# A change to a kernel

A Trainium2 kernel in raw Bass. Each change is traced through the code before it is run; then its result is given, and at the end why.

## The inputs

From the reference program:

~~~python
D_MODEL = 1024
BATCH = 1
SEQ = 512
DEPTH = 2
A_HEADS = 8
A_HEAD_DIM = 64
IDX_HEADS = 8
IDX_DIM = 64
TOPK_MAX = 256
B_HEADS = 8
Q_RANK = 256
KV_RANK = 128
NOPE_DIM = 64
ROPE_DIM = 32
V_DIM = 64
ROPE_THETA = 10000.0
NUM_BUCKETS = 32
MAX_DISTANCE = 128
D_FF = 2816
CONV_WIDTH = 3
Q_BLOCK = 128
LN_EPS = 1e-5
RMS_EPS = 1e-6
DEEPNORM_ALPHA = (2 * DEPTH) ** 0.25
DEEPNORM_BETA = (8 * DEPTH) ** -0.25
A_WIDTH = A_HEADS * A_HEAD_DIM
B_WIDTH = B_HEADS * V_DIM
SPLIT_SIZES = (A_WIDTH, A_WIDTH, A_WIDTH, IDX_HEADS * IDX_DIM, IDX_DIM, IDX_HEADS,
               Q_RANK, KV_RANK, ROPE_DIM, D_MODEL, D_MODEL)
IN_WIDTH = sum(SPLIT_SIZES)
CHUNK = 64
N_A_LAYERS = DEPTH // 2
N_B_LAYERS = DEPTH - N_A_LAYERS
RET_HEADS = 8
RET_QK_DIM = D_MODEL // RET_HEADS
RET_V_DIM = 2 * RET_QK_DIM
RET_QK_WIDTH = RET_HEADS * RET_QK_DIM
RET_WIDTH = RET_HEADS * RET_V_DIM
RET_IN_WIDTH = 2 * RET_QK_WIDTH + 2 * RET_WIDTH
DIFF_HEADS = 8
DIFF_V_DIM = 2 * DIFF_HEAD_DIM
EPS = 1e-6
def setup_inputs(seed=0):
    out = dict(first_inputs(seed))
    for name, value in second_inputs(seed + 1).items():
        if name != "x":
            out[name + "_2"] = value
    return out
def setup_inputs(seed=0):
    import zlib
    import numpy as np
    out = dict(_drawn_inputs(seed))
    spreads = {}
    factors = {'rel_bias': 8.0,
     'b_ada': 4.835,
     'q_norm_g': 8.0,
     'kv_norm_g': 8.0,
     'conv_b': 8.0,
     'kv_norm_2': 3.154,
     'lam_q2_2': 25.488,
     'lam_k2_2': 200.0,
     'sub_norm_b_2': 119.314,
     'lam_k1_2': 4.104}
    for name, (base, spread) in spreads.items():
        noise = np.random.default_rng([zlib.crc32(name.encode()), seed]).standard_normal(out[name].shape)
        drawn = base * np.exp(spread * noise) if base else spread * noise
        out[name] = jnp.asarray(drawn.astype(out[name].dtype))
    for name, factor in factors.items():
        out[name] = (out[name] * factor).astype(out[name].dtype)
    return out
~~~

## The kernel

This version passes the check below. Parts that the changes do not touch are left out, as marked.

~~~python
import math
from contextlib import ExitStack
import numpy as np
import concourse.bass as bass
from concourse import mybir
fp32 = mybir.dt.float32
fp32r = mybir.dt.float32r
bf16 = mybir.dt.bfloat16
i32 = mybir.dt.int32
ALU = mybir.AluOpType
ACT = mybir.ActivationFunctionType
P = 128
D = 1024
S = 512
DEPTH = 2
KD = D // P
NB = S // P
H = 8
HD = 64
# ... lines 20 to 22 left out
TOPK = 128
# ... lines 24 to 29 left out
SLOT = 2048
GSLOT = 11 * P
KB = 1024
SLOT_IDX, SLOT_GA, SLOT_UQ, SLOT_UKV, SLOT_GB, SLOT_QK, SLOT_VA, SLOT_BR, SLOT_OUT, SLOT_UP, SLOT_DOWN, SLOTS = (
# ... lines 34 to 44 left out
C_ID, C_ONE, C_MEAN, C_TRI, C_THR, C_INV, C_SGN, C_LNE, C_RMSE, C_SEL, C_HALF, NC = (
# ... lines 46 to 85 left out
def build(nc, a):
    ctx = ExitStack()
    with ctx:
# ... lines 89 to 107 left out
        rope = keep("rope", 2 * S)
# ... lines 109 to 122 left out
        ident, ones, mean_w = ck[:, C_ID:C_ID + P], ck[:, C_ONE:C_ONE + P], ck[:, C_MEAN:C_MEAN + P]
        causal = ck[:, C_TRI:C_TRI + 512]
        ln_eps, rms_eps = ck[:, C_LNE:C_LNE + 1], ck[:, C_RMSE:C_RMSE + 1]
        gates = sb("gates", [P, 16, S], 109 * KB)
        iq = sb("iq", [P, 4, S], 141 * KB)
        ik2 = sb("ik2", [P, S], 149 * KB)
        c_sq = [sb(f"c_sq{i}", [P, S], (151 + 2 * i) * KB) for i in range(3)]
        kr_raw = sb("kr_raw", [P, S], 157 * KB)
        kr_swap = sb("kr_swap", [P, S], 159 * KB)
        iw_row = sb("iw_row", [H, S], 161 * KB)
# ... lines 133 to 166 left out
        ada_mid = [sb(f"ada_mid{i}", [P, SLOT], (163 + 8 * i) * KB) for i in range(2)]
        ada_late = [sb(f"ada_late{i}", [P, SLOT], (64 + 8 * i) * KB) for i in range(2)]
        ada_acc = [sb("ada_acc_early", [P, 8, 512], 125 * KB), sb("ada_acc_late", [P, 4, 512], 80 * KB)]
# ... lines 170 to 211 left out
        banks = [ctx.enter_context(nc.psum_tensor(f"bank{i}", [P, 512], fp32)) for i in range(8)]
# ... lines 213 to 218 left out
        tile_done = sem("tile_done")
        tile_evac = sem("tile_evac")
# ... lines 221 to 223 left out
        ada_used = sem("ada_used")
        ada_step = sem("ada_step")
# ... lines 226 to 240 left out
        kr_ready = sem("kr_ready")
        kr_swapped = sem("kr_swapped")
        kr_turned = sem("kr_turned")
        kr_stored = sem("kr_stored")
        iw_ready = sem("iw_ready")
        iw_done = sem("iw_done")
        c_sqd = sem("c_sqd")
        c_ssq = sem("c_ssq")
        c_stdd = sem("c_stdd")
# ... lines 250 to 321 left out
        def tdone(l, t):
            return TILE_PRE + l * TILES + t + 1
# ... lines 324 to 328 left out
        NU = len(units)
# ... lines 330 to 337 left out
        PAIRS = [(i, p) for i in range(1, NB) for p in range(H // 2)]
        NI = 2 * len(PAIRS)
# ... lines 340 to 344 left out
        BESIDE_TILE, BESIDE_LAST = (TILE_BRB, TILE_GB, TILE_GA, TILE2_G2), (3, KD - 1, KD - 1, KD - 1)
# ... lines 346 to 350 left out
        def _(sp):
# ... lines 352 to 360 left out
            def ada(k, ring):
                sp.wait_ge(ada_used, k - 1)
                sp.dma_start(ring[k % 2][:, :], a["w_ada"][k]).then_inc(ada_full[k % 2], 16)
            def weights(l, m, src):
                n = slot_no(l, m)
                if n >= 2:
                    sp.wait_ge(w_ready, n - 1)
                sp.dma_start(w_raw[n % 2][:, 0:src.shape[-1]], src).then_inc(w_full[n % 2], 16)
            def weights_loop(l, m, count, src, at):
                with sp.Fori(0, count // 2) as it:
                    for s in range(2):
                        sp.wait_ge(w_ready, it * 2 + (slot_no(l, m) + s - 1))
                        cols = src.shape[-1]
                        sp.dma_start(w_raw[(slot_no(l, m) + s) % 2][:, 0:cols],
                                     src[bass.ds(it * 2 + (at + s), 1), :, :].rearrange("o p n -> p (o n)")
                                     ).then_inc(w_full[(slot_no(l, m) + s) % 2], 16)
            for m in range(2):
                weights(0, m, a["w_stream"][0, m])
            for i in range(NB):
                n = (i + 1) * P
                with sp.Fori(0, 2) as it:
                    for q in range(4):
                        G = i * 8 + q
                        sp.wait_ge(bias_out, it * 4 + (G + 3))
                        sp.dma_start(bias_dram[:, bass.ds(it * 64 + G * 16, 16), 0:n], stage[q][:, 0:n]
# ... lines 386 to 388 left out
            for l in range(DEPTH):
                ws = a["w_stream"][l]
                k = 24 * l + 8
# ... lines 392 to 398 stand in the diff
                                sp.wait_ge(tile_done, tdone(l, -1))
                        ada(k, ada_mid)
                        k += 1
                    if m == 5:
                        sp.wait_ge(kr_ready, l + 1)
                        for r in (64, 80):
                            sp.dma_start(kr_swap[r:r + 16, :], kr_raw[144 - r:160 - r, :]).then_inc(kr_swapped, 16)
                sp.wait_ge(kr_turned, l + 1)
                sp.wait_ge(ada_used, 2 * (12 * l + 12))
                for h in range(H):
                    sp.dma_start(km[64:96, h, :], rope[0:32, 0:S]).then_inc(kr_stored, 16)
                for m in range(SLOT_GB + 1, SLOT_BR):
                    weights(l, m, ws[m - 1])
                for u, (i, h) in enumerate(units):
# ... lines 413 to 418 left out
                    else:
                        sp.wait_ge(logit, U - 3)
# ... lines 421 to 429 stand in the diff
                        for s in range(2):
                            weights(l, SLOT_DOWN + 2 * f + s, a["w_down"][l, 2 * f + s])
# ... lines 432 to 436 left out
            ws = a["w_stream2"]
            tab = a["consts2"]
            weights(2, 0, ws[0])
            weights(2, 1, ws[1])
            sp.wait_ge(std_done, 2 * DEPTH)
            sp.dma_start(rope[:, :], tab[:, D_RC:D_DC]).then_inc(tab_loaded, 16)
# ... lines 443 to 446 left out
            weights_loop(2, 2, SLOT2_OUTA, ws, 2)
# ... lines 448 to 451 left out
            sp.dma_start(rope[:, :], tab[:, D_DC:D_SW1]).then_inc(tab_loaded, 16)
            sp.dma_start(mean_w, tab[:, D_SW2:D_BLK]).then_inc(tab_loaded, 16)
            sp.dma_start(causal, tab[:, D_BLK:D_DEC]).then_inc(tab_loaded, 16)
            weights_loop(2, SLOT2_OUTA + 2, SLOTS2 - SLOT2_OUTA - 2, ws, SLOT2_OUTA + 2)
# ... lines 456 to 460 left out
        def _(pool):
            def lo_parts(r, cols):
                for at in range(0, cols, 512):
                    part = slice(at, min(at + 512, cols))
                    ins = nc.gpsimd.tensor_tensor(w_lo[r][:, part], w_raw[r][:, part], w_hi[r][:, part].bitcast(fp32),
# ... lines 466 to 470 left out
            def lo_loop(first, count, cols):
                with pool.Fori(0, count // 2) as it:
# ... lines 473 to 484 left out
            for k in range(8):
                if k >= 2:
                    pool.wait_ge(ada_used, k - 1)
# ... lines 488 to 525 left out
        def _(pe):
# ... lines 527 to 553 left out
            def ada_group(first, halves, late, bank):
                pe.wait_ge(ada_used, 2 * (first + halves))
# ... lines 556 to 563 left out
            def bias_units(i, it):
                n = (i + 1) * P
                for q in range(4):
                    G = i * 8 + q
# ... lines 568 to 586 left out
            def attention(l, kind):
# ... lines 588 to 595 left out
                for t in range(NU + 6):
# ... lines 597 to 635 left out
                    if kind == 0 and t >= 5 and (t - 5) % H == H - 1:
# ... lines 637 to 640 left out
                        for j in range(4):
                            ins = nc.tensor.transpose(banks[2][:, j * P:(j + 1) * P], O[i % 2][:, j * P:(j + 1) * P],
                                                      ident)
                        ins.then_inc(yt_done, 1)
                    for tt, k in BESIDE[kind][t] if t < len(BESIDE[kind]) else ():
                        if kind == 0:
                            m, cols = SLOT_BR + tt // 4, slice((tt % 4) * 512 + k * P, (tt % 4) * 512 + (k + 1) * P)
                            bank, xh, xl = 3, yb_hi, yb_lo
                        else:
                            m, cols = SLOT_GB + tt // 2, slice((tt % 2) * D + k * P, (tt % 2) * D + (k + 1) * P)
                            bank, xh, xl = 2 + tt % 2, h_hi, h_lo
# ... lines 652 to 654 left out
                        ins = mm3(banks[bank][:, :], split(l, m), cols, xh[:, k, :], xl[:, k, :],
# ... lines 656 to 658 left out
            def stat(w, bank, src, f, first=0):
                return nc.tensor.matmul(banks[bank][:, :], w, src, start=(f == first), stop=(f == KD - 1))
# ... lines 661 to 679 left out
            def first_slot(l, m, t, xh, xl, ready, count, nbanks=4):
# ... lines 681 to 684 left out
                for k in range(KD):
                    pe.wait_ge(ready, count + k + 1)
# ... lines 687 to 689 left out
                        if k == KD - 1:
                            ins.then_inc(tile_done, 1)
            for l in range(DEPTH):
# ... lines 693 to 719 stand in the diff
                        if k == 0:
                            wait_slot(l, m)
                            wait_bank(l, t, 2)
# ... lines 723 to 729 left out
                pe.wait_ge(c_done, 3 * (l + 1))
                w = split(l, SLOT_UQ)
# ... lines 732 to 737 stand in the diff
                        ada_group(12 * l + 4, 8, 0, 7)
                w = split(l, SLOT_UKV)
# ... lines 740 to 751 left out
                for tt in range(8):
# ... lines 753 to 758 left out
                    if tt == 0:
                        pe.wait_ge(o_evac, NU * (A + 1))
                        pe.wait_ge(tile_evac, tdone(l, TILE_QK - 1))
                        for i in range(NB):
                            for j in range(4):
                                ins = nc.tensor.transpose(banks[i][:, j * P:(j + 1) * P], OM[i][:, j * P:(j + 1) * P], ident)
# ... lines 765 to 783 left out
                for f in range(KD):
                    m = SLOT_BR + 2 + f // 4
# ... lines 786 to 789 left out
                first_slot(l, SLOT_OUT, TILE_OUT, m_hi, m_lo, tile_evac, tdone(l, TILE_BRA) - 1, 2)
                norm_stats(l, 0, 1)
                for f in range(2, KD):
                    if f % 2 == 0:
                        wait_slot(l, SLOT_OUT + f // 2)
                    wait_bank(l, TILE_OUT + f, 2)
                    tile(banks[f % 2][:, :], split(l, SLOT_OUT + f // 2), (f % 2) * D, m_hi, m_lo, KD
# ... lines 797 to 859 left out
            def squares(e):
                for f in range(KD):
                    pe.wait_ge(sq_ready, KD * (2 * DEPTH + e) + f + 1)
                    stat(ones, 4, sq[f % 2][:, :], f).then_inc(sq_used, 1)
# ... lines 864 to 913 left out
            stat(ones, 4, sqp[0][:, :], 0).then_inc(sq_used, 1)
# ... lines 915 to 921 left out
            stat(ones, 4, sqp[1][:, :], KD - 1).then_inc(sq_used, 1)
# ... lines 923 to 985 left out
            for f in range(KD):
# ... lines 987 to 995 left out
                if f:
                    pe.wait_ge(sq_ready, e0 + f)
                    stat(ones, 4, sq[(f - 1) % 2][:, :], f - 1).then_inc(sq_used, 1)
            pe.wait_ge(sq_ready, e0 + KD)
            stat(ones, 4, sq[1][:, :], KD - 1).then_inc(sq_used, 1)
        @block.scalar
        def _(act):
# ... lines 1003 to 1008 left out
            def chain(ins):
                nonlocal n_act
                n_act += 1
                ins.then_inc(act_c, 1)
                act.wait_ge(act_c, n_act)
# ... lines 1014 to 1030 left out
            def steps(i, it, q):
                n, G = min(i + 1 + q // 4, NB) * P, i * 8 + q
                act.wait_ge(bias_mm, it * 4 + (G + 1))
                for g in range(2):
                    A_(step_a[q % 4][g][:, 0:n], posf[:, 0:n], ACT.Sign, scale=-1.0,
                       bias=qhalf[:, bass.ds(it * 16 + (4 * G + g), 1)]).then_inc(step_act, 1)
            def out(i, it, q):
# ... lines 1038 to 1040 left out
                A_(stage[q][:, 0:n], banks[4 + q % 2][:, 0:n], ACT.Identity, bias=relc[:, 0:1]).then_inc(bias_out, 1)
# ... lines 1042 to 1065 left out
            def outputs(kind, Ai, i, bank):
                act.wait_ge(yt_done, Ai * NB + i + 1)
                out = h_hi[:, 0:4, i * P:(i + 1) * P] if kind == 0 else yb_hi[:, :, i * P:(i + 1) * P]
                A_(out, bank[:, :].rearrange("p (j q) -> p j q", j=4), ACT.Copy).then_inc(yt_hi, 1)
            def softmax(l, kind):
# ... lines 1071 to 1073 left out
                for t in range(NU + 8):
                    tt = ended(kind, t - 1)
                    if kind == 1 and tt is not None:
                        act.wait_ge(tile_done, tdone(l, TILE_GB + tt))
                        A_(gates[:, KD + tt, :], banks[2 + tt % 2][:, :], ACT.Copy).then_inc(tile_evac, 1)
# ... lines 1079 to 1099 left out
            def norm_tile(l, which, t, f, split_after=None):
# ... lines 1101 to 1106 left out
                evac(l, t + f, ytmp[f % 2][:, :], 2, scale=mod[l][:, gate:gate + 1]).then_inc(tile_evac, 1)
                if f == 4:
                    act.wait_ge(mean_done, k + 1)
                    A_(ln_shift[:, :], banks[4][:, :], ACT.Copy, scale=2.0).then_inc(shift_ready, 1)
# ... lines 1111 to 1119 left out
            def norm_tail(l, which):
                k = 2 * l + which
                act.wait_ge(var_ready, k + 1)
                A_(ln_rstd[:, :], ln_rstd[:, :], ACT.Sqrt, bias=ln_eps).then_inc(std_done, 1)
                g, b = (P_LN1G, P_LN1B) if which == 0 else (P_LN2G, P_LN2B)
                last = k == 2 * DEPTH - 1
                if not last:
                    act.wait_ge(gb_ready, k + 1)
                    for j in range(KD):
# ... lines 1129 to 1131 left out
                        how = dict(bias=ln_gb[:, 8 + j:9 + j], scale=ln_gb[:, j:j + 1])
# ... lines 1133 to 1135 left out
                for f in range(KD):
                    act.wait_ge(zn_ready, k * KD + f + 1)
                    A_(x[:, f, :], x[:, f, :], ACT.Identity, bias=par[l][:, b + f:b + f + 1],
                       scale=par[l][:, g + f:g + f + 1]).then_inc(x_ready, 1)
# ... lines 1140 to 1146 left out
            for l in range(DEPTH):
                if l == 0:
                    for j in range(2, KD):
                        make_h(j)
                    A_(rope[64:128, 0:S], ang[3][64:128, :], ACT.Sin)
                    A_(rope[64:128, S:2 * S], ang[2][64:128, :], ACT.Sin).then_inc(rope_ready, 1)
                for t in range(8):
                    if t < 4:
                        evac(l, t, iq[:, t, :]).then_inc(tile_evac, 1)
                    elif t == 4:
                        act.wait_ge(tile_done, tdone(l, t))
                        A_(ik2[0:64, :], banks[0][0:64, :], ACT.Copy)
                        act.wait_ge(kr_ready, l + 1)
# ... lines 1160 to 1163 left out
                        split_hi(l, SLOT_IDX + t // 2 + 2)
                for j in range(3):
                    act.wait_ge(tile_evac, tdone(l, 5 + j))
# ... lines 1167 to 1175 stand in the diff
                            s_ = banks[4 + 2 * (u % 2) + c][:, 0:n]
# ... lines 1177 to 1185 stand in the diff
                            A_(c_hi[:, j, :], c_raw[:, j, :], ACT.Copy).then_inc(c_hid, 1)
                    if tt is not None and tt % 2:
                        m = SLOT_GA + tt // 2 + 2
# ... lines 1189 to 1194 left out
                act.wait_ge(ada_used, 2 * (12 * l + 12))
                act.wait_ge(kr_turned, l + 1)
# ... lines 1197 to 1204 left out
                for tt in range(8):
                    A_(gates[:, KD + tt, :], gates[:, KD + tt, :], ACT.Sigmoid).then_inc(sig_ready, 1)
                    act.wait_ge(tile_done, tdone(l, TILE_QK + tt))
                    out, scale = (qa[:, tt, :], HD ** -0.5) if tt < 4 else (ka[:, tt - 4, :], 1.0)
                    A_(out, banks[4 + tt % 4][:, :], ACT.Copy, scale=scale).then_inc(tile_evac, 1)
# ... lines 1210 to 1221 left out
                for f in range(KD + 1):
                    if f in (4, KD):
                        act.wait_ge(tile_done, tdone(l, TILE_BRA + f - 1))
                        split_hi(l, SLOT_BR + f // 4 + 3)
# ... lines 1226 to 1228 left out
                for f in range(KD):
                    norm_tile(l, 0, TILE_OUT, f, (SLOT_OUT + f // 2 + 2,) if f % 2 else None)
                norm_tail(l, 0)
                A_(silu_one[:, :], ck[:, C_ONE:C_ONE + 1], ACT.Silu)
                with act.Fori(0, KF // 2) as it:
                    for s in range(2):
                        t = TILE_UP + 2 * s
                        j0 = l * KF + s
                        def first_tap(c):
                            w2 = par[l][:, bass.ds(it * 2 + (P_CW + 2 * 44 + 22 * c + s), 1)]
                            b = par[l][:, bass.ds(it * 2 + (P_CB + 22 * c + s), 1)]
                            act.wait_ge(tile_done, it * 4 + tdone(l, t + c))
                            A_(cv[s][c][:, :], banks[(t + c) % 4][:, :], ACT.Identity, bias=b, scale=w2
# ... lines 1242 to 1249 left out
                        A_(u_hi[:, bass.ds(it * 2 + s, 1), :].rearrange("p o s -> p (o s)"), banks[4 + s][:, :], ACT.Copy
# ... lines 1251 to 1261 left out
            def rms_root(e, out):
                act.wait_ge(sq_used, KD * (2 * DEPTH + e + 1))
                A_(out[:, :], banks[4][:, :], ACT.Sqrt, bias=rms_eps, scale=1.0 / D).then_inc(std_done, 1)
# ... lines 1265 to 1276 left out
            def values_loop(m, t, groups, dst, half):
                with act.Fori(0, groups) as it:
                    act.wait_ge(half_done, it + (DEPTH * HALVES + half + 1))
                    split_hi_loop(it, 2, m + 2)
                    for b in range(NB):
                        act.wait_ge(tile_done, it * 4 + tdone(2, t + b))
                        A_(dst[:, b, bass.ds(it * 512, 512)], banks[b][:, :], ACT.Copy).then_inc(tile_evac, 1)
# ... lines 1284 to 1302 left out
            for U in range(NB * H):
                p = U % 2
                act.wait_ge(r_var, U + 1)
                A_(bst[:, 32 + p:33 + p], bst[:, 16 + 2 * p + 1:18 + 2 * p], ACT.Sqrt, bias=rms_eps).then_inc(r_std, 1)
# ... lines 1307 to 1340 left out
            for t in range(NU + 11):
# ... lines 1342 to 1364 left out
                if 4 <= t <= NU + 3:
# ... lines 1366 to 1374 left out
                    if h == H - 1:
                        act.wait_ge(r_var, NB * H + i + 1)
                        A_(small[:, 24:32], small[:, 24:32], ACT.Sqrt, bias=rms_eps, scale=1.0 / P).then_inc(r_std, 1)
# ... lines 1378 to 1393 left out
        def _(dve):
# ... lines 1395 to 1398 left out
            def chain(ins):
                nonlocal n_dve
                n_dve += 1
                ins.then_inc(dve_c, 1)
                dve.wait_ge(dve_c, n_dve)
# ... lines 1404 to 1410 left out
            V.tensor_scalar(qhalf[:, :], qpos[:, :], 0.5, None, ALU.add).then_inc(q_ready, 1)
            chain(V.tensor_tensor(relr[:, :], relb[:, 0:8], relb[:, 8:16], ALU.subtract))
            for part in range(3):
                chain(V.tensor_copy(relh[:, :], relr[:, :]))
                chain(V.tensor_copy(relf[:, :], relh[:, :]))
                for h in range(H):
                    ins = V.tensor_scalar(wb[part][:, :, h * 16:(h + 1) * 16],
                                          selc[:, 0:64].rearrange("p (g q) -> p g q", g=4), relf[:, h:h + 1], None, ALU.mult)
                if part < 2:
                    chain(V.tensor_tensor(relr[:, :], relr[:, :], relf[:, :], ALU.subtract))
            V.tensor_tensor(relc[:, :], relb[:, 16:17], selc[:, 64:65], ALU.mult).then_inc(wb_ready, 1)
            def steps(i):
                n = (i + 1) * P
                with dve.Fori(0, 2) as it:
                    for q in range(4):
                        G = 8 * i + q
                        if i >= 2:
                            dve.wait_ge(bias_mm, it * 4 + (G - 16 + 5))
                        for g in range(2):
                            V.tensor_scalar(step_d[:, bass.ds(it * 8 + (16 * (i % 2) + 2 * q + g), 1), 0:n
# ... lines 1431 to 1439 stand in the diff
                            dve.wait_ge(ada_first[s], it * 16 + 16 * (number + 1))
                        else:
                            dve.wait_ge(ada_full[s], it * 16 + 16 * (number - 3))
                        for k in range(4):
                            c = csilu[:, 4 * s + k:4 * s + k + 1]
                            w = ring[s][:, k * 512:(k + 1) * 512]
# ... lines 1446 to 1452 stand in the diff
                            else:
# ... lines 1454 to 1460 stand in the diff
                if s == 0 and k == 0:
                    ins = V.tensor_scalar(acc, w, c, None, ALU.mult)
                else:
                    if k:
# ... lines 1465 to 1471 stand in the diff
                cols = slice(16, 48) if group else slice(0, 16)
                chain(V.tensor_tensor(mod[l][:, cols], banks[6 + group][:, 0:cols.stop - cols.start], par[l][:, cols], ALU.add))
                first = 32 if group else 8
                V.tensor_scalar(mod[l][:, first:first + 8], mod[l][:, first:first + 8], 1.0, None, ALU.add
                                ).then_inc(ada_mod, 1)
# ... lines 1477 to 1487 stand in the diff
            r = slice(64, 128)
            chain(V.tensor_scalar(ang[0][r, :], posf[r, :], ck[r, C_INV:C_INV + 1], None, ALU.mult))
            chain(V.tensor_scalar(ang[1][r, :], ang[0][r, :], 1.0 / (2.0 * math.pi), magic, ALU.mult, ALU.add))
            chain(V.tensor_scalar(ang[1][r, :], ang[1][r, :], magic, None, ALU.subtract))
            chain(V.scalar_tensor_tensor(ang[0][r, :], ang[1][r, :], -c1, ang[0][r, :], ALU.mult, ALU.add))
            chain(V.scalar_tensor_tensor(ang[2][r, :], ang[1][r, :], -c2, ang[0][r, :], ALU.mult, ALU.add))
            chain(V.tensor_scalar(ang[3][r, :], ang[2][r, :], math.pi / 2, None, ALU.add))
            chain(V.tensor_scalar(ang[0][r, :], ang[3][r, :], math.pi, -2.0 * math.pi, ALU.is_gt, ALU.mult))
            chain(V.tensor_tensor(ang[3][r, :], ang[3][r, :], ang[0][r, :], ALU.add))
# ... lines 1497 to 1501 left out
            def logits(l, kind, t):
# ... lines 1503 to 1511 left out
                if kind == 0:
                    dve.wait_ge(bias_full[t % 4], 16 * (l * NU // 4 + t // 4 + 1))
                    chain(V.tensor_tensor(ps, ps, bias_in[t % 4][:, 0:n], ALU.add))
                    if i:
                        mask = sel[:, sel_at[i]:sel_at[i] + n]
                V.tensor_tensor_reduce(out=out, in0=ps, in1=mask, scale=-1.0 if kind == 0 else -MLA_SCALE, scalar=3.0e38,
                                       op0=ALU.add, op1=ALU.min, accum_out=nmax[:, t:t + 1]).then_inc(logit, 1)
            def softmax(l, kind):
# ... lines 1520 to 1522 left out
                for t in range(NU + 8):
                    tt = ended(kind, t - 1)
                    if kind == 0 and tt is not None:
                        dve.wait_ge(tile_done, tdone(l, TILE_BRB + tt))
                        dve.wait_ge(sig_ready, KD * l + tt + 1)
                        V.tensor_tensor(gates[:, KD + tt, :], gates[:, KD + tt, :], banks[3][:, :], ALU.mult
# ... lines 1529 to 1531 left out
                    if 3 <= t <= NU + 2:
# ... lines 1533 to 1536 left out
                        chain(V.reciprocal(rsum[:, u:u + 1], esum[:, u:u + 1]))
                        dve.wait_ge(pv_done, U + 1)
                        if kind == 0 and h == 0 and i >= 2:
                            dve.wait_ge(yt_done, Ai * NB + i - 1)
                        o = OM[i] if kind == 1 else O[i % 2]
# ... lines 1542 to 1550 stand in the diff
                dve.wait_ge(yt_hi, Ai * NB + i + 1)
                hi, lo = (h_hi[:, 0:4], h_lo[:, 0:4]) if kind == 0 else (yb_hi, yb_lo)
                at = (slice(None), slice(0, 4), slice(i * P, (i + 1) * P))
                V.tensor_tensor(lo[at], bank[:, :].rearrange("p (j q) -> p j q", j=4), f32(hi[at]), ALU.subtract
                                ).then_inc(yt_lo, 1)
            def topk_loop(i, steps):
                nonlocal n_dve
                sc = sel[:, sel_at[i]:sel_at[i] + (i + 1) * P]
                with dve.Fori(0, steps) as it:
                    dve.wait_ge(dve_c, it * 2 + n_dve)
                    dve.nop(nofuse=True)
                    V.max(top8[:, :], sc).then_inc(dve_c, 1)
                    dve.wait_ge(dve_c, it * 2 + (n_dve + 1))
                    dve.nop(nofuse=True)
                    V.match_replace(sc, top8[:, :], sc, TAKEN).then_inc(dve_c, 1)
                n_dve += 2 * steps
                dve.wait_ge(dve_c, n_dve)
            def topk_step(i, step):
                n = (i + 1) * P
                sc = sel[:, sel_at[i]:sel_at[i] + n]
                if step < 0:
                    chain(V.tensor_tensor(sc[:, i * P:n], sc[:, i * P:n], causal[:, 384:512], ALU.add))
                elif step < TOPK // 8:
                    chain(V.max(top8[:, :], sc))
                    chain(V.match_replace(sc, top8[:, :], sc, TAKEN))
                else:
                    chain(V.tensor_scalar(sc, sc, 0.5 * TAKEN, NEG, ALU.is_gt, ALU.mult))
            def residual(l, which, t, f):
# ... lines 1579 to 1588 left out
                if f < 4:
                    V.scalar_tensor_tensor(x[:, f, :], x[:, f, :], ALPHA, ytmp[f % 2][:, :], ALU.mult, ALU.add
                                           ).then_inc(z_ready, 1)
                    dve.wait_ge(z_ready, 4 * k + f + 1)
                    if f:
                        ins = V.tensor_tensor(ln_rstd[:, :], x[:, f, :], x[:, 0, :] if f == 1 else ln_rstd[:, :], ALU.add)
# ... lines 1595 to 1598 left out
                else:
                    V.tensor_tensor(x[:, f, :], x[:, f, :], ytmp[f % 2][:, :], ALU.add).then_inc(zc_ready, 1)
                    if f in (5, 6):
                        dve.wait_ge(zc_ready, KD * k + f + 1)
                        ins = V.tensor_tensor(ln_shift[:, :], x[:, f, :], x[:, 4, :] if f == 5 else ln_shift[:, :], ALU.add)
# ... lines 1604 to 1607 left out
                    for j in {4: (1,), 5: (2, 3), 6: (4, 5, 6), 7: ()}[f]:
# ... lines 1609 to 1611 left out
                        V.tensor_tensor(ln_mean[:, :], ln_sq[j % 2][:, :], ln_sq[0][:, :] if j == 1 else ln_mean[:, :], ALU.add
                                        ).then_inc(sq_used, 2 if j == 1 else 1)
            def affine(l, which):
# ... lines 1615 to 1620 left out
                V.tensor_tensor(ln_gb[:, 8:16], ln_gb[:, 8:16], m[:, at:at + 8], ALU.add).then_inc(gb_ready, 1)
            def norm_tail(l, which):
# ... lines 1623 to 1634 left out
                chain(V.reciprocal(ln_rstd[:, :], ln_rstd[:, :]))
# ... lines 1636 to 1646 left out
            ada_take(0, 0)
            for j in range(KD):
                lo_h(0, j)
# ... lines 1650 to 1667 stand in the diff
                        dve.wait_ge(bias_stored[q], 16 * 9)
                for u, (i, p) in enumerate(PAIRS):
                    n = (i + 1) * P
                    out = sel[:, sel_at[i]:sel_at[i] + n]
                    for c in range(2):
# ... lines 1673 to 1676 left out
                        if h == 0:
                            V.tensor_scalar(out, s_, w, None, ALU.mult).then_inc(idx_acc, 1)
# ... lines 1679 to 1688 stand in the diff
                            V.scalar_tensor_tensor(c_raw[:, j, :], c_raw[:, j, :], par[l][:, g:g + 1],
                                                   c_sq[j // 2 * 2][:, :], ALU.mult, ALU.mult).then_inc(c_norm, 1)
                    if u == 9:
                        for j in range(3):
# ... lines 1693 to 1700 stand in the diff
                    if h >= 2:
                        dve.wait_ge(q_sum, H * l + h - 1)
                    V.tensor_tensor(q_cos[h % 2][64:96, :], banks[h % 4][64:96, :], rope[64:96, 0:S], ALU.mult)
                    V.tensor_tensor(q_sin[h % 2][64:96, :], banks[h % 4][96:128, :], rope[96:128, S:2 * S], ALU.mult
                                    ).then_inc(q_rope, 1)
                    if h == 5:
                        ada_take(l, 1)
                for m in range(NB):
                    dve.wait_ge(tile_done, tdone(l, TILE_UV + m))
# ... lines 1710 to 1718 stand in the diff
                softmax(l, 0)
                for f in range(KD + 1):
                    if f < KD:
                        dve.wait_ge(tile_done, tdone(l, TILE_BRA + f))
                        b = banks[f % 4][:, :]
                        chain(V.tensor_tensor(b, b, gates[:, f, :], ALU.mult))
                        V.tensor_tensor(b, b, gates[:, KD + f, :], ALU.add).then_inc(br_sum, 1)
# ... lines 1726 to 1734 left out
                with dve.Fori(0, KF // 2) as it:
                    for s in range(2):
                        t = TILE_UP + 2 * s
                        j0 = l * KF + s
                        def tap(w, c):
                            weight = par[l][:, bass.ds(it * 2 + (P_CW + 44 * w + 22 * c + s), 1)]
                            out = cv[s][c][:, 2 - w:S]
                            return V.scalar_tensor_tensor(out, banks[(t + c) % 4][:, 0:S - 2 + w], weight, out,
                                                          ALU.mult, ALU.add)
# ... lines 1744 to 1752 left out
                        dve.wait_ge(u_hid, it * 2 + (j0 + 1))
                        j = bass.ds(it * 2 + s, 1)
                        V.tensor_tensor(u_lo[:, j, :].rearrange("p o s -> p (o s)"), banks[4 + s][:, :],
# ... lines 1756 to 1762 stand in the diff
                if e is not None:
                    dve.wait_ge(std_done, 2 * DEPTH + e + 1)
                    chain(V.reciprocal(rstd[:, :], rstd[:, :]))
# ... lines 1766 to 1776 left out
            def rotate_loop(tiles, dst, t, swaps):
                with dve.Fori(0, tiles // 2) as it:
                    for q in range(2):
                        g = swaps + q
                        xq = dst[:, bass.ds(it * 2 + q, 1), :].rearrange("p o s -> p (o s)")
                        dve.wait_ge(sw_done, it * 2 + (g + 1))
                        V.tensor_tensor(rt2[q][:, :], banks[4 + q][:, :], rope[:, S:2 * S], ALU.mult).then_inc(rot, 1)
                        V.tensor_tensor(xq, xq, rope[:, 0:S], ALU.mult).then_inc(rot, 1)
                        dve.wait_ge(rot, it * 4 + (2 * g + 2))
                        V.tensor_tensor(xq, xq, rt2[q][:, :], ALU.add).then_inc(qk_ready, 1)
            def post_norm(e, std, tmp, gain):
                dve.wait_ge(std_done, 2 * DEPTH + e + 1)
                chain(V.reciprocal(std[:, :], std[:, :]))
                for f in range(KD):
                    chain(V.scalar_tensor_tensor(tmp[f % 2][:, :], y2[:, f, :], par2[:, gain + f:gain + f + 1], std[:, :],
                                                 ALU.mult, ALU.mult))
                    V.tensor_tensor(x[:, f, :], x[:, f, :], tmp[f % 2][:, :], ALU.add).then_inc(x_ready, 1)
# ... lines 1794 to 1855 left out
            for t in range(NU + 11):
# ... lines 1857 to 1865 left out
                if 1 <= t <= NU:
# ... lines 1867 to 1874 left out
                    V.scalar_tensor_tensor(PD[u % 2][:, 0:n], EX[2 * (u % 2) + 1][:, 0:n], ratio,
                                           EX[2 * (u % 2)][:, 0:n], ALU.mult, ALU.add).then_inc(wd_ready, 1)
# ... lines 1877 to 1912 left out
def kernel(x, c, positions, rel_bias, w_ada, b_ada, w_in, q_norm_g, w_uq, kv_norm_g, w_ukv, w_branch_a, w_branch_b,
# ... lines 1914 to 1923 left out
    def slots(t):
        n, _, k = t.shape
# ... lines 1926 to 1964 left out
    before = np.concatenate([np.zeros((1, H), f), rel[:-1]])
# ... lines 1966 to 1986 left out
~~~

## The check

Each version is built for the chip and then run in the instruction-level simulator with its race detector on. The run must end, and the outputs must be finite and agree with the reference within bounds. A version can fail by a data race, a semaphore race, a deadlock, NaN or inf, wrong values, a read of memory that it has not written, or a refusal by the build. The simulator fills memory that was never written with NaN and refuses most reads of bytes that still belong to an earlier tile. The race detector takes semaphore waits and drains, with what follows from them, as order. Queue order serves between TensorE's matmuls and transposes, except in the row-tile case below; on another engine it does not order a compute instruction's write after an earlier compute instruction's read, whatever the distance. It also counts as data races, when nothing orders them, two engines on one PSUM bank and 32-partition quadrant, reads included; two matmuls from different row tiles of one tiling mode into one bank and quadrant; and two Pool instructions in which different Q7 cores both read or both write the same 16 partitions, the cores being counted from each operand's start partition. A wait on an engine's compute instruction covers its earlier compute instructions. Most reads of SBUF or PSUM bytes last written under another tensor's name are refused, padding included.

## Change 1, to the kernel above

~~~diff
--- before.py
+++ after.py
@@ -392,7 +392,7 @@
                 for m in range(SLOT_IDX, SLOT_GB + 1):
                     if l or m >= 2:
                         weights(l, m, a["w_ukv"][l] if m == SLOT_UKV else ws[m - (m > SLOT_UKV)])
-                    for _ in range((0, 2, 0, 2, 2, 2, 0, 2, 2, 3, 1)[m]):
+                    for _ in range((0, 2, 0, 1, 2, 3, 1, 2, 2, 2, 1)[m]):
                         if k == 24 * l + 8:
                             sp.wait_ge(bias_mm, 4 + 8 * NB)
                             if l:
@@ -421,9 +421,9 @@
                     n = (i + 1) * P
                     sp.dma_start(bias_in[u % 4][:, 0:n], bias_dram[h, i * P:(i + 1) * P, 0:n]
                                  ).then_inc(bias_full[u % 4], 16)
-                    if u == 3:
-                        for m in range(SLOT_BR, SLOT_OUT):
-                            weights(l, m, ws[m - 1])
+                    if u in (3, 5, 7, 12):
+                        m = SLOT_BR + (3, 5, 7, 12).index(u)
+                        weights(l, m, ws[m - 1])
                 weights_loop(l, SLOT_OUT, SLOT_DOWN - SLOT_OUT, ws, SLOT_OUT - 1)
                 for f in range(KD + 1):
                     if f < KD:
@@ -693,27 +693,33 @@
                 first_slot(l, SLOT_IDX, TILE_IDX, h_hi, h_lo, h_ready, KD * hidx(l, 0))
                 for m in range(1, 4):
                     slot_tiles(l, SLOT_IDX + m, TILE_IDX + 2 * m)
+                    if m == 2:
+                        pe.wait_ge(kr_ready, l + 1)
+                        for b in range(NB):
+                            ins = nc.tensor.transpose(banks[4][:, b * H:(b + 1) * H], iw_row[:, b * P:(b + 1) * P],
+                                                      ident[0:H, 0:H])
+                        ins.then_inc(iw_done, 1)
                 pe.wait_ge(ada_mod, 2 * l + 1)
-                pe.wait_ge(kr_ready, l + 1)
-                for m in range(NB):
-                    ins = nc.tensor.transpose(banks[4][:, m * H:(m + 1) * H], iw_row[:, m * P:(m + 1) * P], ident[0:H, 0:H])
-                ins.then_inc(iw_done, 1)
                 pe.wait_ge(iw_ready, l + 1)
                 pe.wait_ge(tile_evac, tdone(l, TILE_IDX + 4))
                 def c_squares(j):
                     pe.wait_ge(c_sqd, 3 * l + j + 1)
                     pe.wait_ge(tile_evac, tdone(l, TILE_IDX + 7))
-                    nc.tensor.matmul(banks[2 + j // 2][:, :], ones, c_sq[j][:, :], start=(j != 1), stop=(j != 0)
+                    if j == 2:
+                        pe.wait_ge(c_stdd, 2 * l + 1)
+                    nc.tensor.matmul(banks[2][:, :], ones, c_sq[j][:, :], start=(j != 1), stop=(j != 0)
                                      ).then_inc(c_ssq, 1)
                 for u, (i, p) in enumerate(PAIRS):
                     n = (i + 1) * P
                     if u >= 2:
                         pe.wait_ge(idx_acc, NI * l + 2 * (u - 1))
+                    if u == 1:
+                        pe.wait_ge(ada_used, 2 * (12 * l + 8))
                     for c in range(2):
                         rows = slice(c * HD, (c + 1) * HD)
                         nc.tensor.matmul(banks[4 + 2 * (u % 2) + c][:, 0:n], iq[rows, p, i * P:(i + 1) * P], ik2[rows, 0:n],
                                          start=True, stop=True).then_inc(idx_s, 1)
-                    if u == 1:
+                    if u == 2:
                         c_squares(2)
                     for tt, k in BESIDE[2][u]:
                         m, t = SLOT_GA + tt // 2, TILE_GA + tt
@@ -732,6 +738,8 @@
                 wait_slot(l, SLOT_UQ)
                 for h in range(H):
                     wait_bank(l, TILE_UQ + h, 2 if h < 2 else 4)
+                    if h == 3:
+                        pe.wait_ge(ada_used, 2 * (12 * l + 12))
                     tile(banks[h % 4][:, :], w, h * 2 * P, c_hi, c_lo, 2).then_inc(tile_done, 1)
                     if h == 3:
                         pe.wait_ge(idx_acc, NI * (l + 1))
@@ -1167,9 +1175,6 @@
                     A_(c_sq[j][:, :], c_raw[:, j, :], ACT.Square).then_inc(c_sqd, 1)
                 for u in range(len(PAIRS) + 1):
                     tt = ended(2, u - 1)
-                    if tt is not None:
-                        act.wait_ge(tile_done, tdone(l, TILE_GA + tt))
-                        A_(gates[:, tt, :], banks[tt % 2][:, :], ACT.Sigmoid).then_inc(tile_evac, 1)
                     if u < len(PAIRS):
                         n = (PAIRS[u][0] + 1) * P
                         for c in range(2):
@@ -1177,9 +1182,14 @@
                             act.wait_ge(idx_s, NI * l + 2 * u + c + 1)
                             A_(s_, s_, ACT.Relu, scale=HD ** -0.5).then_inc(idx_relu, 1)
                     if u == 1:
+                        act.wait_ge(c_ssq, 3 * l + 2)
+                        A_(c_sq[0][:, :], banks[2][:, :], ACT.Sqrt, bias=rms_eps, scale=1.0 / 256).then_inc(c_stdd, 1)
+                    if u == 2:
                         act.wait_ge(c_ssq, 3 * (l + 1))
-                        A_(c_sq[0][:, :], banks[2][:, :], ACT.Sqrt, bias=rms_eps, scale=1.0 / 256).then_inc(c_stdd, 1)
-                        A_(c_sq[2][:, :], banks[3][:, :], ACT.Sqrt, bias=rms_eps, scale=1.0 / 128).then_inc(c_stdd, 1)
+                        A_(c_sq[2][:, :], banks[2][:, :], ACT.Sqrt, bias=rms_eps, scale=1.0 / 128).then_inc(c_stdd, 1)
+                    if tt is not None:
+                        act.wait_ge(tile_done, tdone(l, TILE_GA + tt))
+                        A_(gates[:, tt, :], banks[tt % 2][:, :], ACT.Sigmoid).then_inc(tile_evac, 1)
                     if u == 7:
                         for j in range(3):
                             act.wait_ge(c_norm, 3 * l + j + 1)
@@ -1431,9 +1441,10 @@
                                                    ].rearrange("p o s -> p (o s)"),
                                             posf[:, 0:n], qpos[:, bass.ds(it * 16 + (4 * G + g + 2), 1)], None, ALU.is_le
                                             ).then_inc(step_dve, 1)
-            def ada_halves(number, count, late, part):
+            def ada_halves(number, count, late, part, bank):
+                acc = banks[bank][:, :]
                 with dve.Fori(0, count) as it:
-                    acc = ada_acc[late][:, bass.ds(it + part, 1), :].rearrange("p o s -> p (o s)")
+                    total = ada_acc[late][:, bass.ds(it + part, 1), :].rearrange("p o s -> p (o s)")
                     ring = ada_late if late else ada_early if number < 4 else ada_mid
                     for s in range(2):
                         if number < 4:
@@ -1446,7 +1457,7 @@
                             if s == 0 and k == 0:
                                 ins = V.tensor_scalar(acc, w, c, None, ALU.mult)
                             else:
-                                ins = V.scalar_tensor_tensor(acc, w, c, acc, ALU.mult, ALU.add)
+                                ins = V.scalar_tensor_tensor(total if s and k == 3 else acc, w, c, acc, ALU.mult, ALU.add)
                             if k < 3:
                                 ins.then_inc(ada_step, 1)
                                 dve.wait_ge(ada_step, it * 6 + (number * 6 + 3 * s + k + 1))
@@ -1454,7 +1465,7 @@
                                 ins.then_inc(ada_used, 1)
                                 dve.wait_ge(ada_used, it * 2 + (number * 2 + s + 1))
             def ada_step_at(number, part, s, k):
-                acc, w = ada_acc[0][:, part, :], ada_mid[s][:, k * 512:(k + 1) * 512]
+                acc, total, w = banks[3][:, :], ada_acc[0][:, part, :], ada_mid[s][:, k * 512:(k + 1) * 512]
                 c = csilu[:, 4 * s + k:4 * s + k + 1]
                 if k == 0:
                     dve.wait_ge(ada_full[s], 16 * (number - 3))
@@ -1465,7 +1476,7 @@
                         dve.wait_ge(ada_step, number * 6 + 3 * s + k)
                     else:
                         dve.wait_ge(ada_used, number * 2 + 1)
-                    ins = V.scalar_tensor_tensor(acc, w, c, acc, ALU.mult, ALU.add)
+                    ins = V.scalar_tensor_tensor(total if s and k == 3 else acc, w, c, acc, ALU.mult, ALU.add)
                 ins.then_inc(ada_step if k < 3 else ada_used, 1)
             def ada_take(l, group):
                 dve.wait_ge(ada_sum, 2 * l + group + 1)
@@ -1477,11 +1488,11 @@
             dve.wait_ge(c_ready, 1)
             steps(0)
             steps(1)
-            ada_halves(0, 1, 0, 0)
+            ada_halves(0, 1, 0, 0, 7)
             steps(2)
-            ada_halves(1, 1, 0, 1)
+            ada_halves(1, 1, 0, 1, 7)
             steps(3)
-            ada_halves(2, 2, 0, 2)
+            ada_halves(2, 2, 0, 2, 7)
             magic, c1 = 12582912.0, 6.28125
             c2 = 2.0 * math.pi - c1
             top = 3.1415925
@@ -1542,9 +1553,9 @@
                         V.tensor_scalar(o[:, h * HD:(h + 1) * HD], banks[u % 2][:, 0:HD], rsum[:, u:u + 1], None,
                                         ALU.mult).then_inc(o_evac, 1)
                     if kind == 1 and t < NU:
-                        rest = [(1, e) for e in range(-1, TOPK // 8 + 1)] + [(2, e) for e in range(-1, TOPK // 8 + 1)]
-                        for i, e in rest[len(rest) * t // NU:len(rest) * (t + 1) // NU]:
-                            topk_step(i, e)
+                        rest = range(-1, TOPK // 8 + 1)
+                        for e in rest[len(rest) * t // NU:len(rest) * (t + 1) // NU]:
+                            topk_step(1, e)
                     if kind == 0 and t >= 6 and (t - 6) % H == H - 1:
                         outputs(kind, Ai, (t - 6) // H, banks[2])
             def outputs(kind, Ai, i, bank):
@@ -1650,18 +1661,14 @@
             dve.wait_ge(rope_ready, 1)
             chain(V.tensor_scalar(rope[64:128, S:2 * S], rope[64:128, S:2 * S], ck[64:128, C_SGN:C_SGN + 1], None, ALU.mult))
             for l in range(DEPTH):
-                ada_halves(12 * l + 4, 2, 0, 0)
+                ada_halves(12 * l + 4, 2, 0, 0, 7)
                 dve.wait_ge(tile_done, tdone(l, 4))
                 V.tensor_copy(iw_row[:, :], banks[0][96:96 + H, :])
                 V.tensor_copy(kr_raw[64:96, :], banks[0][64:96, :]).then_inc(kr_ready, 1)
-                ada_halves(12 * l + 6, 1, 0, 2)
-                dve.wait_ge(kr_swapped, 32 * (l + 1))
-                dve.wait_ge(kr_ready, l + 1)
-                chain(V.tensor_tensor(kr_raw[64:96, :], kr_raw[64:96, :], rope[64:96, 0:S], ALU.mult))
-                chain(V.tensor_tensor(kr_swap[64:96, :], kr_swap[64:96, :], rope[64:96, S:2 * S], ALU.mult))
-                V.tensor_tensor(rope[0:32, 0:S], kr_raw[64:96, :], kr_swap[64:96, :], ALU.add).then_inc(kr_turned, 1)
+                ada_halves(12 * l + 6, 1, 0, 2, 7)
                 dve.wait_ge(iw_done, l + 1)
                 V.tensor_scalar(iw_tok[:, :], banks[4][:, 0:32], H ** -0.5, None, ALU.mult).then_inc(iw_ready, 1)
+                ada_halves(12 * l + 7, 1, 0, 3, 7)
                 dve.wait_ge(iw_ready, l + 1)
                 if l == 0:
                     for q in range(4):
@@ -1679,10 +1686,17 @@
                         else:
                             dve.wait_ge(idx_acc, U)
                             V.scalar_tensor_tensor(out, s_, w, out, ALU.mult, ALU.add).then_inc(idx_acc, 1)
+                    if u == 1:
+                        dve.wait_ge(kr_swapped, 32 * (l + 1))
+                        dve.wait_ge(kr_ready, l + 1)
+                        chain(V.tensor_tensor(kr_raw[64:96, :], kr_raw[64:96, :], rope[64:96, 0:S], ALU.mult))
+                        chain(V.tensor_tensor(kr_swap[64:96, :], kr_swap[64:96, :], rope[64:96, S:2 * S], ALU.mult))
+                        V.tensor_tensor(rope[0:32, 0:S], kr_raw[64:96, :], kr_swap[64:96, :], ALU.add).then_inc(kr_turned, 1)
+                    if u == 3:
+                        dve.wait_ge(c_stdd, 2 * l + 1)
+                        chain(V.reciprocal(c_sq[0][:, :], c_sq[0][:, :]))
                     if u == 5:
                         dve.wait_ge(c_stdd, 2 * (l + 1))
-                        chain(V.reciprocal(c_sq[0][:, :], c_sq[0][:, :]))
-                    if u == 6:
                         chain(V.reciprocal(c_sq[2][:, :], c_sq[2][:, :]))
                         for j in range(3):
                             g = (P_QN + j) if j < 2 else P_KVN
@@ -1693,8 +1707,8 @@
                             dve.wait_ge(c_hid, 3 * l + j + 1)
                             V.tensor_tensor(c_lo[:, j, :], c_raw[:, j, :], f32(c_hi[:, j, :]), ALU.subtract
                                             ).then_inc(c_done, 1)
-                    for e in range(40 * u // len(PAIRS), 40 * (u + 1) // len(PAIRS)):
-                        ada_step_at(12 * l + 7 + e // 8, 3 + e // 8, e % 8 // 4, e % 4)
+                    for e in range(32 * u // len(PAIRS), 32 * (u + 1) // len(PAIRS)):
+                        ada_step_at(12 * l + 8 + e // 8, 4 + e // 8, e % 8 // 4, e % 4)
                 dve.wait_ge(idx_acc, NI * (l + 1))
                 for h in range(H):
                     dve.wait_ge(tile_done, tdone(l, TILE_UQ + h))
@@ -1710,9 +1724,10 @@
                     dve.wait_ge(tile_evac, tdone(l, TILE_UV + m - 1))
                     V.tensor_copy(vm[:, m, :], banks[m][:, :]).then_inc(tile_evac, 1)
                 softmax(l, 1)
-                topk_step(3, -1)
-                topk_loop(3, TOPK // 8)
-                topk_step(3, TOPK // 8)
+                for i in (2, 3):
+                    topk_step(i, -1)
+                    topk_loop(i, TOPK // 8)
+                    topk_step(i, TOPK // 8)
                 dve.wait_ge(yt_done, NB * (aidx(l, 1) + 1))
                 for i in range(NB):
                     outputs(1, aidx(l, 1), i, banks[i])
@@ -1756,7 +1771,7 @@
                                         f32(u_hi[:, j, :].rearrange("p o s -> p (o s)")), ALU.subtract).then_inc(u_ready, 1)
                 for f in range(KD):
                     if l == 0 and f in (0, 1, 2, 5):
-                        ada_halves(12 + min(f, 3), 1, 1, min(f, 3))
+                        ada_halves(12 + min(f, 3), 1, 1, min(f, 3), 3)
                     residual(l, 1, TILE_DOWN, f)
                 norm_tail(l, 1)
             def rms_h(which, gain, e):
~~~

### Trace

1. Hunks in order.
- SP: per-slot counts of `ada` loads change; semaphores `ada_used`, `ada_full`, `w_ready`.
- SP: the four `SLOT_BR` weight loads spread over units 3, 5, 7, 12.
- PE: `iw_row` transposes into bank 4 move to `m == 2`. `c_squares` uses bank 2 only, with a `c_stdd` wait; a wait on `ada_used` at `u == 1`; `c_squares(2)` moves to u = 2.
- PE: `ada_used` wait before the UQ tile on bank 3.
- ACT: gate sigmoid follows the relus; the two square roots split over u = 1 and 2.
- DVE: `ada_halves` accumulates in bank 7 (3 for the late ones), `ada_step_at` in bank 3; the last step writes `ada_acc`.
- DVE: number 7 precedes the pairs, the `kr` rotation moves to u = 1, the reciprocals to u = 3 and 5, 32 steps remain instead of 40.
- DVE: top-k of block 2 becomes a loop.

2. Do the load counts still match? The old tuple sums to 16, the new (0,2,0,1,2,3,1,2,2,2,1) to 16, so k = 8..23 for l = 0. Loads fall as m=1: 8,9; m=3: 10; m=4: 11,12; m=5: 13,14,15; m=6: 16; m=7: 17,18; m=8: 19,20; m=9: 21,22; m=10: 23. Number 7 waits `16 * (number - 3)` = 64 on each ring; ring 0 then holds 8,10,12,14, four loads. In layer 1, number 19 waits 256: eight mid, four late and four new loads make sixteen.

3. Does SP block a producer at the front? `kr_ready` needs numbers 4 and 5, so load 11 behind `weights(l, 4)`, which waits for slots 0 to 2 to be split. Slot 2 is split after tile 1 (`split_hi(l, SLOT_IDX + t // 2 + 2)`), ahead of tile 4. Load 14 needs `ada_used` 13, the first half of number 6, which follows tile 4. Load 15 needs 14, the end of number 6. The `kr_swap` copies come next, and number 7 has both loads. Its start follows `iw_done`, which PE gives after slot 2 and `kr_ready`. No cycle.

4. And in the pair loop (12 pairs)? Steps run e = 0,1 at u=0; 2..4 at u=1; 5..7 at u=2; 8,9 at u=3; 10..12 at u=4; 26..28 at u=10; 29..31 at u=11. Load 17 (e=4) follows the split of slot 5, after tile 7. Load 19 (e=12, u=4) follows the split of slot 6, which ACT makes after GA tile 1. An even spread of 64 side-tile steps ends that tile near u=2, with ACT at u=3. PE u=3 needs only `idx_acc` through u=1. Load 23 (e=28, u=10) follows slot 8, after GA tile 5, near ACT u=9. The exact `BESIDE` table is left out; an even spread leaves room.

5. Bank 3 is now reused by successive numbers. The last step reads `banks[3]` and writes `total`; the next number's `V.tensor_scalar(acc, w, c, ...)` overwrites it, waiting only on `ada_full`. Load 2N+2 waits `ada_used` 2N+1, which does not cover the final step at 2N+2. Is that a write after an unordered read? The boundaries e = 7/8, 15/16, 23/24 lie at u = 2/3, 5/6, 8/9. Between them each pair runs `dve.wait_ge(idx_acc, U)` for its second head, on an increment from the first head's DVE instruction of the same pair, issued after the read. That wait covers earlier DVE instructions, so the read is ordered.

6. Within a number, k = 1..3 wait `ada_step`, and s = 1, k = 0 waits `ada_used` 2N+1 in the printed branch. In `ada_halves` each final step waits its own `ada_used` count before the next trip, so bank 7 reuse is ordered too.

7. Who else touches bank 3? IDX tile 7 was evacuated by ACT ahead of its relus, and DVE consumes relu output before e = 0 (its wait is in left-out lines). GA uses `banks[tt % 2]`; the squares have left bank 3. UQ h = 3 waits `ada_used` 2*(12l+12), the count after e = 31. DVE reaches that without waiting for h = 3.

8. Bank 7: the early bias outputs use `banks[4 + q % 2]`, banks 4 and 5, and the first take reads bank 6. Pair 1 is the first to write bank 7 and waits 2*(12l+8), after number 7. Pair 0 uses 4 and 5. `ada_group(..., 7)` comes after all eight numbers.

9. The late halves use bank 3 during DOWN. `norm_tile` evacuates with a ring of 2, which matches banks 0 and 1; the printed statistics bank is 4. The last UP taps on bank 3 precede DVE's wait on `u_hid`, which depends on them through ACT. Layer 1's IDX tiles follow the norm that follows the last half. The PE lines for DOWN are left out, so this rests on the printed ring.

10. Operands: each accumulate has one PSUM input, `acc`, with SBUF `w`, and fp32 output. The Trainium skill says VectorE takes at most one tensor input from PSUM and writes 4-byte dtypes there; both hold. All five-argument calls are updated.

11. Moved transposes: `iw_row` is copied before the `kr_raw` copy that increments `kr_ready`, so it is covered. For bank 4, PE tile 4 already needs evacuations that ACT issues after the bias outputs; `kr_ready` in layer 1 follows DVE's norm work. Pair 0 still waits `iw_ready`, and `ada_mod` still precedes bank 6 use.

12. Squares: j = 0 starts bank 2, j = 1 adds, ACT waits `c_ssq` 3l+2 and reads it into `c_sq[0]`, giving `c_stdd` 2l+1. PE then restarts the bank for j = 2; ACT waits 3l+3 and gives 2l+2. Both overwrites of `c_sq` follow the PE reads. The calls for j = 0 and 1 are in left-out lines; they must come by u = 1, which their order before j = 2 in the earlier version suggests. DVE's reciprocals wait 2l+1 at u = 3 and 2l+2 at u = 5. ACT's u = 7 wait on `c_norm` follows u = 5.

13. Does ACT's reorder stall PE? Relu u waits only `idx_s`, issued before that pair's side tiles. A tile ended at u' is evacuated at u'+1, and its bank is wanted nine side-tile steps later, after pair u'+1's matmuls. ACT u = 1 needs `idx_s` of pair 1, which needs number 7, already before the pairs on DVE.

14. The `kr` rotation at u = 1 keeps `kr_swapped` and `kr_ready`; its consumers wait `kr_turned`, needed only after the slot loop on SP.

15. BR weights: (3,5,7,12) maps to four slots, two for BRB and two for BRA. Slot 2 at u = 5 needs only two logits, which precede any softmax result. The later ones need splits of the first two slots, which previously had to happen with only units 0 to 3 loaded. No cycle appears.

16. Top-k: 18 steps for block 1 are spread over 32 trips, covering -1 to 16 in order. Blocks 2 and 3 run step -1, sixteen loop trips, the final step, with `dve_c` advancing 32 per loop. The kind-0 logits that read `sel` follow on DVE.

17. The riskiest access is the overwrite of bank 3 at each new number. It is closed by `dve.wait_ge(idx_acc, U)` in the same pair. What remains is in unseen placement of side tiles and of the first two squares. The forecast is a pass.

Verdict before the run: it passes the check (chance of passing: 80 in 100).

### Result

The version passed the check. It also gave the right result on a Trainium2 chip.

## Why change 1 passed

A near version failed with a data race:

~~~text
PsumBankConflict: PSUM bank conflict (core 0): PE WRITE(bank3) and the earlier DVE WRITE(bank3) both use PSUM bank 3, partitions 0-31, and nothing orders them: the earlier instruction is DVE instruction #251 and engine PE is only synchronized with DVE instructions through #245.
[cut]
~~~

From that version to this one:

~~~diff
--- before.py
+++ after.py
@@ -739,4 +739,6 @@
                 for h in range(H):
                     wait_bank(l, TILE_UQ + h, 2 if h < 2 else 4)
+                    if h == 3:
+                        pe.wait_ge(ada_used, 2 * (12 * l + 12))
                     tile(banks[h % 4][:, :], w, h * 2 * P, c_hi, c_lo, 2).then_inc(tile_done, 1)
                     if h == 3:
~~~

`ada_step_at` now keeps its running sum in `banks[3]`, which the UQ tile `h == 3` also writes through `banks[h % 4]`. The 32 steps run to u = 11, after the DVE instructions that the printed waits before the UQ loop cover. `c_done`, apparently given in the u = 9 branch, is followed by steps 24 to 31. The pair loop's `idx_acc` wait reaches only pair 9. The wait `idx_acc, NI * (l + 1)` comes after the `h == 3` tile.

`pe.wait_ge(ada_used, 2 * (12 * l + 12))` closes this. Step 31 belongs to number 12l + 11 and raises `ada_used` to 24l + 24, the awaited value. A wait on an engine's compute instruction covers its earlier compute instructions. DVE reaches step 31 without needing the `h == 3` tile, so nothing deadlocks.

The near version lacks those two lines. Its message pairs a PE write with DVE #251 on bank 3, partitions 0-31, with PE synchronized only through #245. Likely #251 is one of the late steps and the PE write is that UQ tile; the message names neither.

The check's text gives the rule of two engines on one PSUM bank and quadrant. The PSUM page calls it a hardware error. The near version on a chip: not run.

The trace in hindsight. The forecast was right, and step 7 decided it: "UQ h = 3 waits `ada_used` 2*(12l+12), the count after e = 31", and that "DVE reaches that without waiting for h = 3". 

Step 17 calls the per-number overwrite of bank 3 the riskiest access; the near run broke at the UQ tile instead, which step 7 had already closed.

Steps 4 and 13 rested on an even spread of side tiles, step 9 on left-out DOWN lines, step 11 on left-out bank users, step 12 on the unseen calls for j = 0 and 1. The pass shows that none of these deadlocks or races in the simulator; the chip run shows a right result.

To carry over. When a running sum moves into a PSUM bank, find the next engine to write that bank and check that a wait before its first write counts the sum's last instruction, not just an earlier result of the same engine.
